# A change to a kernel

A Trainium2 kernel in Tile. Each change is traced through the code before it is run; then its result is given, and at the end why.

## The inputs

From the reference program:

~~~python
D_MODEL = 1024
BATCH = 1
SEQ = 512
DEPTH = 2
GRID_W = 64
CTX_LEN = 256
HEAD_DIM = 64
SCALE = HEAD_DIM ** -0.5
ROPE_HALF = HEAD_DIM // 2
ROPE_FREQS = HEAD_DIM // 4
ROPE_THETA = 10000.0
Q_BLOCK = 128
A_HEADS = 8
A_KV_HEADS = 2
B_HEADS = 8
B_KV_HEADS = 2
WINDOW = 128
C_HEADS = 8
NA_ROWS = 8
NA_COLS = 16
D_HEADS = 8
DECAY_LORA = 64
ICLR_LORA = 64
GATE_LORA = 128
GN_EPS = 64e-5
RMS_EPS = 1e-6
NEG_INF = -1e30
FFN_HIDDEN = -(-8 * D_MODEL // (3 * 256)) * 256
A_Q = A_HEADS * HEAD_DIM
A_KV = A_KV_HEADS * HEAD_DIM
B_Q = B_HEADS * HEAD_DIM
B_KV = B_KV_HEADS * HEAD_DIM
C_W = C_HEADS * HEAD_DIM
D_W = D_HEADS * HEAD_DIM
EVEN_WIDTHS = (A_Q, A_KV, A_KV, B_Q, B_KV, B_KV)
EVEN_IN = A_Q + 2 * A_KV + B_Q + 2 * B_KV
EVEN_MIX = A_Q + B_Q
D_SHIFT_W = 3 * D_W + DECAY_LORA + ICLR_LORA + GATE_LORA
ODD_IN = 3 * C_W + D_SHIFT_W
ODD_MIX = C_W + D_W
N_EVEN = (DEPTH + 1) // 2
N_ODD = DEPTH // 2
_first_inputs = first_inputs
_narrow_inputs = first_inputs
N_MOD = 6
def setup_inputs(seed=0):
    out = dict(first_inputs(seed))
    for name, value in second_inputs(seed + 1).items():
        if name != "x":
            out[name + "_2"] = value
    return out
def setup_inputs(seed=0):
    import zlib
    import numpy as np
    out = dict(_drawn_inputs(seed))
    spreads = {}
    factors = {'rpb_c': 3.354, 'ln_x_b': 2.758, 'norm_g_2': 3.632, 'ssd_conv_b_2': 7.589, 'ssd_d_2': 8.0}
    for name, (base, spread) in spreads.items():
        noise = np.random.default_rng([zlib.crc32(name.encode()), seed]).standard_normal(out[name].shape)
        drawn = base * np.exp(spread * noise) if base else spread * noise
        out[name] = jnp.asarray(drawn.astype(out[name].dtype))
    for name, factor in factors.items():
        out[name] = (out[name] * factor).astype(out[name].dtype)
    return out
~~~

## The kernel

This version passes the check below. Parts that the changes do not touch are left out, as marked.

~~~python
from contextlib import ExitStack
import numpy as np
import concourse.bacc as bacc
import concourse.bass as bass
import concourse.tile as tile
from concourse import bass_utils, mybir
F32 = mybir.dt.float32
F32R = mybir.dt.float32r
AF = mybir.ActivationFunctionType
ALU = mybir.AluOpType
AX = mybir.AxisListType
PSUM = bass.MemoryType.PSUM
P = 128
D = 1024
# ... lines 15 to 35 left out
def _consts():
# ... lines 37 to 66 left out
    return [{k: c[k] for k in ks.split()} for ks in
# ... lines 68 to 116 left out
def pack(i):
# ... lines 118 to 167 left out
    k_, v_, lr_, q_, r_, u_, g_ = np.split(w, [256, 768, 800, 1056, 1568, 2080], axis=1)
# ... lines 169 to 186 left out
    vs["cb"] = _cols(a["ssd_conv_b_2"][0])
# ... lines 188 to 202 left out
    after = iter(())
# ... lines 204 to 220 left out
    run(base)
class Prog:
    def pool(self, es, name, bufs, side="left", **k):
        return es.enter_context(self.tc.tile_pool(name=name, bufs=bufs, side=side, reuse_waits="tile", **k))
    def __init__(self, tc, aps, off, es):
        self.tc, self.nc, self.a = tc, tc.nc, aps
        nc = self.nc
        self.big = self.pool(es, "big", 1)
        self.off, self.at = off, {}
        for n in ("vecs", "consts"):
            self.load_c(n, self.big)
        xx = self.big.tile([P, KD * T], F32, name="x")
        self.x = {0: xx[:, :KD * TX].rearrange("p (k t) -> p k t", k=KD), TX: xx[:, KD * TX:].rearrange("p (k t) -> p k t", k=KD)}
        self.fill_q = []
        self.acc = self.big.tile([P, T], F32, name="acc")
        self.summed, self.fold = set(), None
    def xs(self, k, seg):
        t0, n = seg
        return self.x[TX][:, k, t0 - TX:t0 - TX + n] if t0 >= TX else self.x[0][:, k, t0:t0 + n]
    def load_c(self, name, pool):
        t = pool.tile(list(self.a[name].shape), F32, name=name)
        self.nc.sync.dma_start(out=t, in_=self.a[name])
        for k, (o, n) in self.off[name].items():
            self.at[k] = t[:, o:o + n]
    def v(self, name):
        return self.at[name]
    c = v
    def bank(self, n=512, rows=P):
        return self.ps.tile([P, 512], F32, tag="mm", name="mm")[:rows, :n]
    def bank2(self):
        return self.ps2.tile([P, 1024], F32, tag="s2", name="s2")
    def psum(self, es, **bufs):
        self.ps = self.pool(es, "ps", bufs["mm"], space=PSUM)
        if "s2" in bufs:
            self.ps2 = self.pool(es, "ps2", bufs["s2"], space=PSUM)
        if "tp" in bufs:
            self.pst = self.pool(es, "pst", bufs["tp"], space=PSUM)
    def weights(self, side):
        self.wes = ExitStack()
        self.wp = self.pool(self.wes, "wp", 2, side)
    def sbuf(self, es, side="left"):
        self.wk = self.pool(es, "wk", 2, side)
    def bank_t(self):
        return self.pst.tile([P, 512], F32, tag="tp", name="tp")
    def split(self, hi, lo, src):
        self.nc.scalar.copy(hi, src)
        self.nc.vector.tensor_tensor(out=lo, in0=src, in1=hi.bitcast(F32), op=ALU.subtract)
    def load_w(self, dr, kt, n=P, split=1):
        nc = self.nc
        w = self.wp.tile([P, kt, n], F32, tag="w", name="w")
        nc.sync.dma_start(out=w if split == 1 else w.rearrange("p (m k) n -> p m k n", m=split), in_=dr)
        hi = self.wp.tile([P, kt, n], F32R, tag="whi", name="whi")
        lo = self.wp.tile([P, kt, n], F32R, tag="wlo", name="wlo")
        self.split(hi, lo, w)
        return hi, lo
    def mm3(self, outs, w, acts, kt):
        nc = self.nc
        whi, wlo = w
        for k in range(kt):
            s, e = k == 0, k == kt - 1
            for o, (ah, al) in zip(outs, acts):
                nc.tensor.matmul(o, whi(k), ah(k), start=s, stop=False)
            for o, (ah, al) in zip(outs, acts):
                nc.tensor.matmul(o, whi(k), al(k), start=False, stop=False)
            for o, (ah, al) in zip(outs, acts):
                nc.tensor.matmul(o, wlo(k), ah(k), start=False, stop=e)
    def dense(self, dr, kt, act, segs):
        hi, lo = self.load_w(dr, kt)
# ... lines 289 to 349 left out
    def mod_dots(self, blk, l, out, pool):
# ... lines 351 to 354 left out
        cb = pool.tile([P, 2, D], F32, name="cb")
        nc.sync.dma_start(out=cb, in_=self.a[f"cv_{blk}"].rearrange("i d -> (i d)").partition_broadcast(P))
# ... lines 357 to 361 left out
        def step(n):
            if n == 0:
                load(0)
                self.tc.keep_in_program_order(nc.scalar.activation(out=cb, in_=cb, func=AF.Silu))
            for j in (2 * n, 2 * n + 1):
                load(j + 1)
                w = loaded.pop(j)
                for i in range(2):
                    t = pool.tile([P, D], F32, tag="wdot", name="wdot")
                    dot = nc.vector.scalar_tensor_tensor(out=t, in0=w, scalar=1.0, in1=cb[:, i], op0=ALU.mult, op1=ALU.mult,
# ... lines 372 to 374 left out
            nc.vector.tensor_tensor(out=o, in0=o, in1=bm[:, 2 * n:2 * n + 2].unsqueeze(2).to_broadcast([P, 2, 2]), op=ALU.add)
        return [lambda n=n: step(n) for n in range(24)]
    def mod_chunks(self, st, out):
# ... lines 378 to 380 left out
        def step(n, bufs=None):
# ... lines 382 to 389 left out
            nc.scalar.copy(e, ps[:, 0:256])
            pt = self.bank_t()
            for j in range(2):
                nc.tensor.transpose(pt[:, 128 * j:128 * j + 128], e[:, 128 * j:128 * j + 128], self.c("ident"))
            o = out[:, 2 * n:2 * n + 2, :]
            nc.vector.tensor_reduce(out=o, in_=pt[:, 0:256].rearrange("p (j g r) -> p j r g", j=2, g=4)[:, :, 0:2, :],
                                    op=ALU.add, axis=AX.X)
            nc.vector.tensor_tensor(out=o, in0=o, in1=bm[:, 2 * n:2 * n + 2].unsqueeze(2).to_broadcast([P, 2, 2]),
                                    op=ALU.add)
        return [lambda *b, n=n: step(n, *b) for n in range(24)]
    def fill(self, n):
        for _ in range(min(n, len(self.fill_q))):
            self.fill_q.pop(0)()
    def gain(self, name, mod, i0, out=None, at=slice(0, KD)):
        g = out if out is not None else self.big.tile([P, KD, 2], F32, tag="gains", name=f"gs_{name}", bufs=2)
        self.nc.vector.scalar_tensor_tensor(out=g[:, at], in0=mod[:, i0:i0 + 8][:, at], scalar=1.0,
                                            in1=self.v(name)[:, at].unsqueeze(2).to_broadcast([P, at.stop - at.start, 2]),
# ... lines 407 to 437 left out
    def rsqrt(self, ps, n):
        nc = self.nc
        r = self.wk.tile([P, TX], F32, tag="rs", name="rs")[:, :n]
        nc.scalar.activation(out=r, in_=ps, func=AF.Ln, bias=self.c("eps"))
        nc.scalar.activation(out=r, in_=r, func=AF.Exp, scale=-0.5)
        return r
    def norm_steps(self, hi, lo, segs, gs, mod, i_sh, cm=False, rstd=None, by_seg=True):
# ... lines 445 to 454 left out
    def norm_tile(self, hi, lo, k, seg, r, base, gs, mod, i_sh, cm):
# ... lines 456 to 467 left out
        nc.scalar.activation(out=h, in_=t, func=AF.Identity, bias=sh)
        nc.vector.scalar_tensor_tensor(out=pv(lo[:, k, at]), in0=t, scalar=sh, in1=h.bitcast(F32), op0=ALU.add, op1=ALU.subtract)
    def final(self, name, out=None):
        nc = self.nc
        with ExitStack() as es:
            self.psum(es, mm=2)
# ... lines 474 to 489 left out
    def squares(self, m, segs, pss):
# ... lines 491 to 496 left out
        for acc, g, pss in todo:
            for seg, ps in zip(segs, pss):
                at = acc[:, seg[0]:seg[0] + seg[1]]
                nc.scalar.activation(out=ps if m else at, in_=self.xs(m, seg), func=AF.Square, scale=g)
# ... lines 501 to 506 left out
    def folded(self, gs):
# ... lines 508 to 514 left out
        def rstd(seg):
# ... lines 516 to 524 left out
            nc.scalar.activation(out=la, in_=ps[0], func=AF.Ln, bias=self.c("eps"))
            nc.scalar.activation(out=w, in_=la, func=AF.Exp, scale=-1.0)
            nc.vector.tensor_tensor(out=w, in0=w, in1=ps[1], op=ALU.mult)
            nc.scalar.activation(out=w, in_=w, func=AF.Ln, bias=self.c("eps"))
            nc.vector.tensor_tensor(out=w, in0=w, in1=la, op=ALU.add)
            nc.scalar.activation(out=w, in_=w, func=AF.Exp, scale=-0.5)
            nc.scalar.activation(out=r, in_=la, func=AF.Exp, scale=-0.5)
# ... lines 532 to 539 left out
    def ffn(self, blk, l, mod, gs, segs, first, last, ahead=None):
# ... lines 541 to 544 left out
        with ExitStack() as es:
            self.psum(es, mm=8)
# ... lines 547 to 555 left out
            if ahead:
                self.fill_q = self.mod_dots(*ahead, hp)
            j0 = 0
            for nj in (8, 7, 7):
                ah = hp.tile([P, 8, nt], F32R, tag="ah", name="ah")
                al = hp.tile([P, 8, nt], F32R, tag="al", name="al")
                for j in range(nj):
# ... lines 563 to 567 left out
                    for (t0, n), g_, u_ in zip(loc if j0 + j else first, pg, pu):
# ... lines 569 to 571 left out
                        self.split(ah[:, j, t0:t0 + n], al[:, j, t0:t0 + n], g)
# ... lines 573 to 582 left out
            assert not self.fill_q
# ... lines 584 to 597 left out
    def evac(self, out, pss, segs):
        for ps, (t0, n) in zip(pss, segs):
            self.nc.scalar.copy(out[:, t0:t0 + n], ps)
# ... lines 601 to 610 left out
    def stack_q(self, src, pool, n=T):
        nc = self.nc
        res = []
        for h in range(2):
            a, b = 64 * h, 64 - 64 * h
            st = pool.tile([P, n], F32R, tag=f"qst{h}", name="qst")
            nc.scalar.copy(st[a:a + 64, :n], src[a:a + 64, :n])
            nc.vector.tensor_tensor(out=st[b:b + 64, :n], in0=src[a:a + 64, :n], in1=st[a:a + 64, :n].bitcast(F32),
                                    op=ALU.subtract)
            res.append(st)
        return res
    def stack_k(self, src, h, pool, n=T, tag="kst"):
        nc = self.nc
        a, b = 64 * h, 64 - 64 * h
        hi = pool.tile([P, T], F32R, tag=f"{tag}h{h}", name="ksth")
        lo = pool.tile([P, T], F32R, tag=f"{tag}l{h}", name="kstl")
        s = src[a:a + 64, :n]
        nc.scalar.copy(hi[a:a + 64, :n], s)
        nc.scalar.copy(hi[b:b + 64, :n], s)
        for o in (a, b):
            nc.vector.tensor_tensor(out=lo[o:o + 64, :n], in0=s, in1=hi[a:a + 64, :n].bitcast(F32), op=ALU.subtract)
# ... lines 632 to 634 left out
        hi, lo = kst
# ... lines 636 to 641 left out
    def softmax(self, S, n, pool, scale, sink=None):
        nc = self.nc
        st = pool.tile([P, 4], F32, tag="st", name="st", bufs=8)
        m, nm, l, e = (st[:, i:i + 1] for i in range(4))
        nc.vector.tensor_reduce(out=m, in_=S, op=ALU.max, axis=AX.X)
        if sink is None:
            nc.vector.tensor_scalar(out=nm, in0=m, scalar1=-scale, scalar2=None, op0=ALU.mult)
        else:
            nc.vector.tensor_scalar(out=nm, in0=m, scalar1=-scale, scalar2=sink[1], op0=ALU.mult, op1=ALU.min)
            nc.scalar.activation(out=e, in_=sink[0], func=AF.Exp, bias=nm)
        p = pool.tile([P, T], F32, tag="p", name="p", bufs=3)[:, :n]
        nc.scalar.activation(out=p, in_=S, func=AF.Exp, bias=nm, scale=scale, accum_out=l)
# ... lines 654 to 658 left out
    def attend(self, units, keys, first, third, pool, background, n=12):
# ... lines 660 to 662 left out
        for i in range(nu + 3):
# ... lines 664 to 670 left out
            if 0 <= v < nu:
                u, p = pend.pop(0)
                pt, halves = self.transpose_p(p, keys(u) * P, pool, v)
# ... lines 674 to 681 left out
            if 0 <= v < nu:
                pts.append(pt)
# ... lines 684 to 687 left out
    def transpose_p(self, p, n, pool, eng):
        kt = n // P
        pt = pool.tile([P, 6, P], F32, tag="pt", name="pt", bufs=3)[:, :kt]
        return pt, self.transpose_steps(p, kt, pt, eng)
    def transpose_steps(self, p, kt, pt, eng):
        nc = self.nc
        for i, k0 in enumerate(range(0, kt, 3)):
# ... lines 695 to 698 left out
            src = ps[:, :w * P].rearrange("p (k q) -> p k q", q=P)
            if (eng + i) % 2 == 0:
                nc.scalar.copy(pt[:, k0:k0 + w], src)
            else:
                nc.vector.tensor_copy(pt[:, k0:k0 + w], src)
# ... lines 704 to 709 left out
    def even(self, mod, gs, begin):
        nc, a = self.nc, self.a
        segs = (SEG_X, SEG_C)
        with ExitStack() as es:
            pool = lambda name, bufs: self.pool(es, name, bufs)
            e2 = ExitStack()
            self.psum(e2, mm=2, s2=2, tp=1)
            psy = self.pool(e2, "psy", 1, space=PSUM)
# ... lines 718 to 750 left out
            def done_v(hf, pv):
                v = ep.tile([P, T], F32, tag="qn", name="v")
                yield from self.evac(v, pv, segs)
                for i in range(2):
                    pt = self.bank_t()
                    for j in range(3):
                        nc.tensor.transpose(pt[:, j * P:j * P + P], v[:, (3 * i + j) * P:(3 * i + j + 1) * P], self.c("ident"))
                    nc.vector.tensor_copy(vt[:, 3 * i:3 * i + 3, 128 * hf:128 * hf + 128], pt[:, 0:384].rearrange("p (k q) -> p k q", q=P))
# ... lines 759 to 792 left out
            def third(u, pts):
# ... lines 794 to 801 left out
                if b == nb - 1:
                    nc.scalar.copy(y[:, 4 * att + qt, half * TX:half * TX + nb * P], yp[:, :nb * P])
# ... lines 804 to 827 left out
            self.fill(len(self.fill_q))
            yh = ep.tile([P, KD, T], F32R, tag="ehi", name="yh")
            yl = ep.tile([P, KD, T], F32R, tag="elo", name="yl")
            for k in range(KD):
                for t0, n in segs:
                    self.split(yh[:, k, t0:t0 + n], yl[:, k, t0:t0 + n], y[:, k, t0:t0 + n])
            e2.close()
            self.psum(es, mm=8)
# ... lines 836 to 838 left out
    def odd(self, mod, gs):
        nc, a = self.nc, self.a
        with ExitStack() as outer:
            dp = self.pool(outer, "oddd", 1, space=bass.MemoryType.DRAM)
            R = dict(y=self.x[TX].rearrange("p k t -> p (k t)").rearrange("p (g t) -> p g t", g=4))
            with ExitStack() as es:
# ... lines 845 to 848 left out
                with ExitStack() as e2:
                    self.psum(e2, mm=2, s2=2, tp=1)
                    psy = self.pool(e2, "psy", 1, space=PSUM)
# ... lines 852 to 864 left out
                for nm, shape in (("bo", [P, 4, TX]), ("gt", [P, 4, TX]), ("r", [P, 4, TX]), ("v", [P, 4, TX]), ("k", [P, 4, T]), ("kap", [P, 4, T]), ("vtok", [T, 512])):
                    R[nm] = dp.tile(shape, F32, name=f"{nm}_d")
                with ExitStack() as e2:
                    self.psum(e2, mm=6, tp=2)
                    self.rwkv_inputs(R, hi, lo)
                    self.fill(len(self.fill_q))
            self.wes.close()
            self.wp = self.pool(outer, "wp", 3, "right")
            self.rwkv(R, mod, outer, inner)
    def neighbourhood(self, yc, hi, lo, psy):
        nc, a = self.nc, self.a
        win = a["wo_in"]
        with ExitStack() as es:
# ... lines 878 to 894 left out
            def done_v(p, po):
# ... lines 896 to 905 left out
                bias = []
# ... lines 907 to 921 left out
            def first(u):
                p, m, h = u
                kst, qst, vt, bias = ready[p]
# ... lines 925 to 953 left out
    def rwkv_inputs(self, R, hi, lo):
        nc, a = self.nc, self.a
        both = (SEG_X, SEG_C)
        with ExitStack() as es:
# ... lines 958 to 1068 left out
            def values(p):
                def done(po):
# ... lines 1071 to 1075 left out
                    for i in range(2):
                        pt = self.bank_t()
# ... lines 1078 to 1086 left out
    def rwkv(self, R, mod, outer, inner):
# ... lines 1088 to 1090 left out
        with ExitStack() as es:
# ... lines 1092 to 1125 left out
            def turn(ps, src):
                for j in range(2):
                    nc.tensor.transpose(ps[:, P * j:P * j + P], src[:, 2 * j:2 * j + 2].rearrange("p g t -> p (g t)"), ident)
# ... lines 1129 to 1133 left out
            def pre(d, i):
# ... lines 1135 to 1146 left out
                if (d, g) not in ths:
                    b0 = base(2 * g)
                    th = up.tile([P, 2, 4, P], F32, tag="th", name="th")
                    for q, rhs in ((0, R["ru"]), (1, R["ra"])):
# ... lines 1151 to 1154 left out
                        nc.scalar.activation(out=th[:, q], in_=ps.rearrange("p (q t) -> p q t", q=4), func=AF.Tanh, scale=0.5)
# ... lines 1156 to 1164 left out
                nc.vector.tensor_tensor(out=ld, in0=L, in1=ld, op=ALU.subtract)
                E = up.tile([P, 4, 2, 64], F32, tag="E", name="E", bufs=3)
                e0, e1 = E[:, :, 0], E[:, :, 1]
                nc.scalar.activation(out=e0, in_=ld, func=AF.Exp)
                nc.scalar.activation(out=em, in_=L, func=AF.Exp, scale=-1.0)
                gc = up.tile([P, 4], F32, tag="gc", name="gc", bufs=4)
                nc.scalar.activation(out=gc, in_=L[:, :, 63 if d == 0 else 0], func=AF.Exp)
# ... lines 1172 to 1174 left out
                nc.vector.scalar_tensor_tensor(out=kd, in0=av, scalar=-1.0,
                                               in1=self.v("k_a").unsqueeze(2).to_broadcast([P, 4, 64]),
# ... lines 1177 to 1185 left out
                if isx:
                    nc.scalar.activation(out=e1, in_=L, func=AF.Exp)
# ... lines 1188 to 1194 left out
                nc.scalar.copy(A, stack(ps))
# ... lines 1196 to 1199 left out
                nc.vector.tensor_tensor(out=X, in0=i64, in1=X, op=ALU.subtract)
                expand(bx, X, (nc.scalar, nc.scalar))
                yield
                def inverse_t():
# ... lines 1204 to 1206 left out
                    nc.scalar.copy(Ti, stack(ps))
# ... lines 1208 to 1215 left out
                if isx:
                    u.update(rk=bd("rk"), rb=bd("rb"))
# ... lines 1218 to 1222 left out
                    for h in range(2):
                        nc.vector.tensor_tensor(out=on(u["rb"], h), in0=ps[HALF[h]], in1=mask(d, 7)[HALF[h]], op=ALU.mult)
                yield
                if i < 11:
# ... lines 1227 to 1229 left out
                    nc.scalar.copy(u["kt"], stack(ps))
# ... lines 1231 to 1234 left out
                    nc.scalar.copy(u["bt"], ps)
                yield
                for l in range(1, 6):
# ... lines 1238 to 1249 left out
                    nc.vector.tensor_tensor(out=blk(X), in0=blk(X), in1=blk(stack(pd)), op=ALU.subtract)
                    if l < 5:
                        for h in range(2):
                            nc.scalar.copy(blk(on(bx, h)), blk(X[HALF[h]]))
# ... lines 1254 to 1271 left out
            def serial(d, i):
# ... lines 1273 to 1279 left out
                nc.scalar.activation(out=on(r1, 0), in_=stack(p1)[HALF[0]], func=AF.Copy, scale=-1.0)
# ... lines 1281 to 1285 left out
                nc.scalar.copy(un, stack(p2))
                yield
                if i < 11:
# ... lines 1289 to 1296 left out
                    gcb = u["gc"].unsqueeze(2).to_broadcast([P, 4, 64])
# ... lines 1298 to 1305 left out
                if isx:
                    py = pb()
                    prod(py, (N, u["b1"]), (u["vs"], u["rk"]), (un, u["rb"]))
                    c = ci - 4
                    yy = y[:, :, 64 * c:64 * c + 64]
                    if (c < 4) == (d == 0):
                        nc.scalar.copy(yy, stack(py))
# ... lines 1313 to 1319 left out
            def others():
                yh, yl = parts()
                for k in range(4):
                    t = self.wp.tile([P, 4, P], F32, tag="w", name="yck").rearrange("p k t -> p (k t)")
                    nc.sync.dma_start(out=t, in_=R["yc"][:, k])
                    self.split(yh[:, k], yl[:, k], t)
                    yield
                yield from self.odd_out(0, yh, yl, mod)
            def readout(cols, yh, yl):
                of = lambda t_: t_.rearrange("p (n t) -> p n t", t=P)[:, cols]
                for g in range(4):
                    bo, gt, rs, sq = (sm(nm).rearrange("p (n q) t -> p n (q t)", n=2) for nm in ("kx", "kk", "L", "em"))
# ... lines 1332 to 1340 left out
                    nc.scalar.activation(out=rs, in_=pv, func=AF.Ln, bias=self.c("gneps"))
                    nc.scalar.activation(out=rs, in_=rs, func=AF.Exp, scale=-0.5)
# ... lines 1343 to 1345 left out
                    self.split(of(yh[:, g]), of(yl[:, g]), rs)
# ... lines 1347 to 1367 left out
        with ExitStack() as es:
            self.psum(es, mm=8)
# ... lines 1370 to 1379 left out
    def two_halves(self, name, m, k0):
        w = self.load_w(self.a[name][m:m + 2][:, :, k0:k0 + 4].rearrange("m p k n -> p m k n"), KD, split=2)
# ... lines 1382 to 1399 left out
    def ab(self, mod, gs):
        nc, a = self.nc, self.a
        segs = (SEG_X, SEG_C)
        with ExitStack() as es:
            gp = self.pool(es, "abg", 1)
            t = lambda shape, nm, dt=F32: gp.tile([P] + shape, dt, name=nm)
# ... lines 1406 to 1408 left out
            with ExitStack() as e2:
                self.psum(e2, mm=6, tp=2)
                hp = self.pool(e2, "abh", 1, "right")
# ... lines 1412 to 1434 left out
                def plain(j, dst, scale=1.0):
                    def done(po):
                        for o, (t0, n) in zip(po, segs):
                            nc.scalar.activation(out=dst[:, t0:t0 + n], in_=o, func=AF.Copy, scale=scale)
                        yield
                    return dense(j, done)
                with ExitStack() as e3:
# ... lines 1442 to 1449 left out
                    def values(h):
                        def done(po):
                            v = mp.tile([P, T], F32, tag="gu", name="gv", bufs=2)
                            for o, (t0, n) in zip(po, segs):
                                nc.scalar.copy(v[:, t0:t0 + n], o)
                            for _ in range(3):
                                yield
                            for i in range(2):
                                pt = self.bank_t()
                                for j in range(3):
                                    nc.tensor.transpose(pt[:, j * P:j * P + P], v[:, (3 * i + j) * P:(3 * i + j + 1) * P],
                                                        self.c("ident"))
                                nc.vector.tensor_copy(G["vt"][:, 3 * i:3 * i + 3, h], pt[:, 0:384].rearrange("p (k q) -> p k q", q=P))
                                yield
                        return dense(12 + h, done)
                    def norm_v():
                        st = mp.tile([P, 6, 6], F32, name="bst")
                        mv = mp.tile([P, 6, 2], F32, name="bmv")
                        for i in range(6):
                            pt = self.bank_t()
                            for j in range(4):
                                nc.tensor.transpose(pt[:, j * P:j * P + P], gf[:, j, i * P:i * P + P], self.c("ident"))
                            nc.vector.bn_stats(out=st[:, i], in_=pt)
                            nc.vector.bn_aggr(out=mv[:, i], in_=st[:, i])
                            nc.scalar.copy(vn[:, i], pt)
# ... lines 1475 to 1477 left out
                        nc.scalar.activation(out=rs, in_=rs, func=AF.Ln, bias=self.c("eps"))
                        nc.scalar.activation(out=rs, in_=rs, func=AF.Exp, scale=-0.5)
                        for i in range(6):
                            nc.vector.tensor_scalar(out=vn[:, i], in0=vn[:, i], scalar1=mv[:, i, 0:1], scalar2=mv[:, i, 1:2],
                                                    op0=ALU.subtract, op1=ALU.mult)
                            nc.gpsimd.tensor_tensor(out=vn[:, i], in0=vn[:, i], in1=vng, op=ALU.mult)
                            yield
                    def gated(g):
                        def done(po):
# ... lines 1487 to 1489 left out
                            for t0, n in segs:
# ... lines 1491 to 1496 left out
                                nc.vector.tensor_tensor(out=by(s), in0=by(ps),
                                                        in1=spb[:, g].unsqueeze(1).to_broadcast([P, n // P, P]), op=ALU.add)
                                nc.vector.tensor_tensor(out=s, in0=s, in1=u[:, t0:t0 + n], op=ALU.mult)
                                self.split(yh[:, g, t0:t0 + n], yl[:, g, t0:t0 + n], s)
# ... lines 1501 to 1514 left out
            with ExitStack() as e2:
                self.psum(e2, mm=3, tp=3)
                gla["rest"](e2)
                weave(self.out_half("wa_out", 4, (yh, yl), segs, mod), gla["work"](), 0.8)
            self.psum(es, mm=6, tp=2)
# ... lines 1520 to 1522 left out
            for k in range(4):
                for t0, n in segs:
                    self.split(zh[:, k, t0:t0 + n], zl[:, k, t0:t0 + n], G["r"][:, k, t0:t0 + n])
            run(self.out_half("wa_out", 0, (zh, zl), segs, mod, True, 0, KD - 2))
            self.last_pair(self.two_halves("wa_out", KD - 2, 0), 4, (zh, zl), segs, mod, 16)
    def gla_tools(self, G, U, es):
# ... lines 1529 to 1535 left out
        ch = lambda t_: t_.rearrange("p (c t) -> p c t", t=64)
        pools = {0: self.pool(es, "glu0", 1)}
        def prep(p):
            if p == 0:
                self.lnexp()
            for d in range(2):
                gb = self.v("gateb")[:, 2 * d + p:2 * d + p + 1]
                t_ = lambda nm: up.tile([P, T], F32, tag=nm, name=nm)
                e, m, b = t_("e"), t_("m"), t_("b")
                for t0, n in segs:
# ... lines 1546 to 1548 left out
                    nc.scalar.activation(out=e[:, at], in_=ps, func=AF.Abs, bias=gb)
                    nc.vector.tensor_scalar(out=m[:, at], in0=ps, scalar1=gb, scalar2=0.0, op0=ALU.add, op1=ALU.min)
                yield
                nc.scalar.activation(out=e, in_=e, func=AF.Exp, scale=-1.0)
                nc.scalar.activation(out=e, in_=e, func=AF.Ln, bias=1.0)
                nc.vector.tensor_tensor(out=m, in0=m, in1=e, op=ALU.subtract)
                rv = (lambda t_: t_) if d == 0 else (lambda t_: t_[:, ::-1])
                nc.vector.tensor_tensor_scan(out=rv(b), data0=self.c("scan"), data1=rv(m), initial=0.0, op0=ALU.mult, op1=ALU.add)
                last = ch(b)[:, :, 63 if d == 0 else 0]
                yield
                u = {nm: pools[p].tile([P] + shape, F32, name=f"{nm}{d}{p}")
                     for nm, shape in (("qd", [T]), ("kn", [T]), ("kt", [6, P]), ("gl", [12]))}
                nc.scalar.activation(out=u["gl"], in_=last, func=AF.Exp, scale=1.0 / 16)
                nc.vector.tensor_tensor(out=ch(m), in0=last.unsqueeze(2).to_broadcast([P, 12, 64]), in1=ch(b), op=ALU.subtract)
                nc.scalar.activation(out=m, in_=m, func=AF.Exp, scale=1.0 / 16)
                nc.scalar.activation(out=u["kn"], in_=b, func=AF.Exp, scale=-1.0 / 16)
# ... lines 1565 to 1567 left out
                nc.scalar.activation(out=u["qd"], in_=b, func=AF.Exp, scale=1.0 / 16)
                nc.vector.tensor_tensor(out=u["qd"], in0=u["qd"], in1=G["q"][:, p], op=ALU.mult)
                yield
                for i in range(2):
                    pt = self.bank_t()
                    for j in range(3):
                        nc.tensor.transpose(pt[:, j * P:j * P + P], m[:, (3 * i + j) * P:(3 * i + j + 1) * P], ident)
                    nc.scalar.copy(u["kt"][:, 3 * i:3 * i + 3], pt[:, 0:384].rearrange("p (k q) -> p k q", q=P))
                    yield
                U[d, p] = u
        def rest(e2):
            pools[1] = self.pool(e2, "glu1", 1)
            pools["s"] = self.pool(e2, "gls", 1)
            pools["t"] = self.pool(e2, "glt", 2)
            pools["ps"] = self.pool(e2, "gps", 2, space=PSUM)
# ... lines 1583 to 1606 left out
        def group(i0, p):
            tp = pools["t"]
            chunks = [(i, e) for i in range(2) for e in range(2)]
            parts = []
            for h in range(2):
# ... lines 1612 to 1619 left out
                s2 = tp.tile([P, 2, 2, 64], F32, tag=f"s2{h}", name="s2")
                nc.vector.tensor_tensor(out=s2, in0=ps, op=ALU.mult,
                                        in1=self.c("tri").rearrange("p (d l) -> p d l", d=2).unsqueeze(2).to_broadcast([P, 2, 2, 64]))
# ... lines 1623 to 1646 left out
            sq = tp.tile([P, 2, 2, P], F32, tag="osq", name="osq")
            st = tp.tile([P, 4], F32, tag="ost", name="ost")
# ... lines 1649 to 1651 left out
            nc.scalar.activation(out=st, in_=st, func=AF.Ln, scale=1.0 / P, bias=self.c("eps"))
            nc.scalar.activation(out=st, in_=st, func=AF.Exp, scale=-0.5)
            for h, po in enumerate(pos):
                nc.vector.tensor_tensor(out=sq[:, h], in0=po, in1=st[:, 2 * h:2 * h + 2].unsqueeze(2).to_broadcast([P, 2, P]),
# ... lines 1656 to 1659 left out
            pt = self.bank_t()
            for h in range(2):
                for i in range(2):
                    nc.tensor.transpose(pt[:, (2 * h + i) * P:(2 * h + i + 1) * P], sq[:, h, i], ident)
            for h in range(2):
                hd = 2 * p + h
                y = G["r"][:, hd, i0 * P:i0 * P + 256]
                nc.vector.scalar_tensor_tensor(out=y, in0=pt[:, 256 * h:256 * h + 256], scalar=self.v("glag")[:, hd:hd + 1], in1=y,
# ... lines 1668 to 1690 left out
    def ssd_dt(self, n, ps, tmp, pool, Z):
# ... lines 1692 to 1694 left out
        nc.scalar.copy(raw, ps)
        yield
        pt = self.bank_t()
        for c in range(nk):
            nc.tensor.transpose(pt[:, c * P:c * P + P], raw[:, c * P:c * P + P], self.c("ident"))
        t_ = lambda nm: pool.tile([P, nk, 64], F32, name=nm)
        row = lambda nm: self.v(nm).unsqueeze(1).to_broadcast([P, nk, 64])
# ... lines 1702 to 1704 left out
        nc.vector.tensor_tensor(out=z, in0=pt[:, :n].rearrange("p (c j) -> p c j", c=nk)[:, :, 0:64], in1=row("dtb"), op=ALU.add)
        nc.scalar.activation(out=e, in_=z, func=AF.Abs)
        nc.scalar.activation(out=e, in_=e, func=AF.Exp, scale=-1.0)
        ea = pool.tile([P, 64], F32, name="eal")
        nc.scalar.activation(out=ea, in_=self.v("alog"), func=AF.Exp)
# ... lines 1710 to 1720 left out
        nc.vector.scalar_tensor_tensor(out=dta, in0=dt, scalar=-1.0, in1=ea.unsqueeze(1).to_broadcast([P, nk, 64]),
                                       op0=ALU.mult, op1=ALU.mult)
        yield
        yield
        Z.update(dt=dt, ac=t_("ac"), dtw=t_("dtw"), ed=t_("ed"))
        for nm, m0, m1 in (("dtw", "su", "sl"), ("ed", "ones", "ones"), ("ac", "tu", "tl")):
            ps = self.bank_t()
            for c in range(nk):
                for d, m in ((0, m0), (1, m1)):
                    o = 64 * c + 32 * d
# ... lines 1731 to 1737 stand in the diff
        nc.vector.tensor_tensor(out=Z["dtw"], in0=Z["dtw"], in1=dt, op=ALU.mult)
        pt = self.bank_t()
        for c in range(nk):
            nc.tensor.transpose(pt[0:64, c * P:c * P + P], Z["ac"][:, c], self.c("ident"))
        act = tmp[0:64, 0]
        nc.vector.tensor_copy(act, pt[0:64, :n])
        if "acd" in Z:
            nc.sync.dma_start(out=Z["acd"].rearrange("c j t -> j c t"), in_=act.rearrange("j (c t) -> j c t", c=nk))
    def ssd_conv(self, j, ps, n, pool, bufs, dst):
        nc = self.nc
        w = lambda t: self.v("cw")[:, 24 * t + j:24 * t + j + 1]
        pc = bufs[self.nconv % 2]
        self.nconv += 1
        nc.scalar.copy(pc[:, 2:n + 2], ps)
        acc = pool.tile([P, n], F32, tag="cva", name="cva", bufs=2)
        nc.scalar.activation(out=acc, in_=ps, func=AF.Identity, scale=w(2), bias=self.v("cb")[:, j:j + 1])
        for t in (0, 1, 3, 4):
            nc.vector.scalar_tensor_tensor(out=acc, in0=pc[:, t:t + n], scalar=w(t), in1=acc, op0=ALU.mult, op1=ALU.add)
        th = pc[:, 2:n + 2]
        nc.scalar.activation(out=th, in_=acc, func=AF.Tanh)
        nc.vector.scalar_tensor_tensor(out=dst, in0=th, scalar=1.0, in1=acc, op0=ALU.add, op1=ALU.mult)
    def ssd_part(self, n, hi, lo, sp, R):
# ... lines 1760 to 1768 left out
        hb = lambda nm, c, d, g: R[nm][:, c, 32 * d + 8 * g:32 * d + 8 * g + 8].unsqueeze(2).to_broadcast([P, 8, 64])
        tl = lambda nm, shape, bufs: sp.tile([P] + shape, F32, tag=nm, name=nm, bufs=bufs)
        def dense(j, done):
            return self.dense_steps(a["ws_in"][j], KD, (hi, lo), ((0, n),), lambda po: done(po[0]))
        def tokens(src, dst):
            pt = self.bank_t()
            for c in range(nk):
                nc.tensor.transpose(pt[:, c * P:c * P + P], src[:, c * P:c * P + P], self.c("ident"))
            nc.scalar.copy(dst, pt[:, :n].rearrange("p (c j) -> p c j", c=nk))
        def prep(g, r):
            def feature(nm, j):
                def done(ps):
                    r[nm] = tl(nm, [n], 1 if nm == "B" else 2)
                    self.ssd_conv(j, ps, n, sp, cbuf, r[nm])
                    yield
                    if nm == "B":
# ... lines 1785 to 1789 left out
            def inner(i):
                def done(ps):
# ... lines 1792 to 1800 left out
                    if full:
                        nc.scalar.activation(out=x, in_=x, func=AF.Copy, scale=self.v("dskip")[:, 4 * g + i:4 * g + i + 1])
# ... lines 1803 to 1812 left out
        def state(r, c, old, dst, psum, xw):
            ps = psum()
            nc.tensor.matmul(ps, r["Bt"][:, c], xw, start=True, stop=True)
            if old is None:
                nc.scalar.copy(dst, ps)
# ... lines 1818 to 1820 left out
    def ssd(self, mod, gs):
        nc, a = self.nc, self.a
        zbuf = self.x[TX].rearrange("p k t -> p (k t)").rearrange("p (i t) -> p i t", i=4)
        with ExitStack() as es:
            dp = self.pool(es, "ssdd", 1, space=bass.MemoryType.DRAM)
            states = dp.tile([2, 4, P, 512], F32, name="sst")
            acd = dp.tile([4, 64, P], F32, name="acd")
            hp = self.pool(es, "ssdh", 1)
            self.load_c("c_ssd", hp)
            self.load_c("v_ssd", hp)
            for nm in ("cw", "cb"):
                nc.vector.tensor_scalar(out=self.v(nm), in0=self.v(nm), scalar1=0.5, scalar2=None, op0=ALU.mult)
            hi = hp.tile([P, KD, TX], F32R, name="shi")
            lo = hp.tile([P, KD, TX], F32R, name="slo")
            with ExitStack() as e2:
                self.sbuf(e2)
                self.psum(e2, mm=2, tp=2)
                sp = self.pool(e2, "ssdc", 1)
                chi = sp.tile([P, KD, TC], F32R, name="chi")
                clo = sp.tile([P, KD, TC], F32R, name="clo")
                run(self.norm_steps(chi, clo, (SEG_C,), gs, mod, 0))
                norm = self.norm_steps(hi, lo, (SEG_X,), gs, mod, 0, cm=True)
                self.ssd_context(chi, clo, states, sp, e2, norm)
                run(norm)
            self.ssd_tokens(hi, lo, states, acd, zbuf, mod, es)
    def ssd_context(self, hi, lo, states, sp, es, other):
        nc = self.nc
        R = {}
        psg = self.pool(es, "psseg", 2, space=PSUM)
        dense, prep, weigh, decay, state, tl = self.ssd_part(TC, hi, lo, sp, R)
        tmp = sp.tile([P, 4, TC], F32, name="dtmp")
        dts = dense(24, lambda ps: self.ssd_dt(TC, ps, tmp, sp, R))
        rs = [{} for _ in range(4)]
        run(chain([dts] + prep(0, rs[0])))
        psum = lambda: psg.tile([P, 512], F32, tag="seg", name="seg")
        for g in range(4):
            def work():
                for d in range(2):
# ... lines 1859 to 1861 left out
                    state(rs[g], d, None, S, psum, xw[0])
# ... lines 1863 to 1865 left out
                    state(rs[g], 1 - d, old, S2, psum, xw[1])
# ... lines 1867 to 1871 left out
    def ssd_tokens(self, hi, lo, states, acd, zbuf, mod, es):
# ... lines 1873 to 1875 left out
        self.psum(es, mm=2, tp=2)
        psg = self.pool(es, "psseg", 2, space=PSUM)
        psy = self.pool(es, "psy", 2, space=PSUM)
        psum = lambda: psg.tile([P, 512], F32, tag="seg", name="seg")
        R = dict(acd=acd)
# ... lines 1881 to 1885 left out
        def zs(g):
            def one(i):
                def done(ps):
                    z = zbuf[:, i]
                    nc.scalar.activation(out=z, in_=ps, func=AF.Tanh, scale=0.5)
# ... lines 1891 to 1908 left out
        def tail(g, r, t0, n):
# ... lines 1910 to 1924 left out
            nc.scalar.activation(out=q, in_=ps, func=AF.Ln, scale=float(D // 512), bias=self.c("eps"))
            nc.scalar.activation(out=q, in_=q, func=AF.Exp, scale=-0.5)
# ... lines 1927 to 1929 left out
            for i in range(4):
# ... lines 1931 to 1933 left out
                nc.scalar.copy(h, y[:, i])
                nc.vector.tensor_tensor(out=r["yl"][:, i, tt], in0=y[:, i], in1=h.bitcast(F32), op=ALU.subtract)
            yield
        def math(g, r, before, first):
# ... lines 1938 to 1941 left out
            ps = psum()
# ... lines 1943 to 1945 left out
            cb = []
            for d, m in ((0, "tu"), (1, "tl")):
                t_ = tl(f"cb{d}", [nk, P], 1)
                nc.vector.tensor_tensor(out=t_, in0=ps.rearrange("p (c t) -> p c t", c=nk),
                                        in1=self.c(m).unsqueeze(1).to_broadcast([P, nk, P]), op=ALU.mult)
                cb.append(t_)
            units = [(c if d == 0 else nk - 1 - c, d) for c in range(nk) for d in range(2)]
            loaded, made = {}, {}
            def load(u):
                c, d = u
                rb = tl("rb", [8, P], 3)
                j0 = 32 * d + 8 * g
                nc.sync.dma_start(out=rb, in_=acd[c, j0:j0 + 8].rearrange("j t -> (j t)").partition_broadcast(P))
                loaded[u] = rb
            def elementwise(u):
# ... lines 1961 to 1973 stand in the diff
                hb = R["dt"][:, c, 32 * d + 8 * g:32 * d + 8 * g + 8].unsqueeze(2).to_broadcast([P, 8, 64])
                nc.gpsimd.tensor_tensor(out=v8(x), in0=v8(r["xt"][:, c]), in1=hb, op=ALU.mult)
                made[u] = rb, ch, x
            yield
            yield from before
            load(units[0])
            load(units[1])
            elementwise(units[0])
            yield
            yield
            for i, u in enumerate(units):
# ... lines 1985 to 1994 left out
                M, ch, x = made.pop(u)
                y = psy.tile([P, 4, P], F32, tag="y", name="y")
                for q in range(4):
                    for w, rhs in ((x, M), (S[d], ch)):
# ... lines 1999 to 2004 left out
                if more:
                    S2 = tl(f"S{d}", [512], 2)
                    state(r, c, old, S2, psum, xw)
# ... lines 2008 to 2016 left out
        before = iter(())
# ... lines 2018 to 2024 left out
def program(tc, aps, off, parts=("L0", "L1", "M0", "M1")):
    nc = tc.nc
    with ExitStack() as es:
# ... lines 2028 to 2035 left out
        def gains(blk, l):
            if (blk, l) not in mods:
                with ExitStack() as e2:
                    K.sbuf(e2)
                    K.fill_q = K.mod_dots(*ahead(blk, l), K.pool(e2, "dots", 1))
# ... lines 2041 to 2043 left out
        if "L0" in parts:
            mod = K.big.tile([P, 48, 2], F32, tag="mod", name="mod_1_0", bufs=2)
            g1 = K.big.tile([P, KD, 2], F32, tag="gains", name="gs_first", bufs=2)
            def begin(pool):
                K.fill_q = K.mod_chunks(K.mod_start(pool), mod)
                first = [K.fill_q[j + 4 * i] for j in range(4) for i in range(2)]
                del K.fill_q[:8]
# ... lines 2051 to 2097 left out
~~~

## The check

Each version is built for the chip and then run in the instruction-level simulator with its race detector on. The run must end, and the outputs must be finite and agree with the reference within bounds. A version can fail by a data race, a semaphore race, a deadlock, NaN or inf, wrong values, a read of memory that it has not written, or a refusal by the build. The simulator fills memory that was never written with NaN and refuses most reads of bytes that still belong to an earlier tile. Tile gives a tile its slot at its first write; tiles of one tag take their slots in the order in which the code first writes them, while other ready work may be reordered; a deadlock over slots is found when the kernel is built. The race detector takes semaphore waits and drains, with what follows from them, as order. Queue order serves between TensorE's matmuls and transposes, except in the row-tile case below; on another engine it does not order a compute instruction's write after an earlier compute instruction's read, whatever the distance. It also counts as data races, when nothing orders them, two engines on one PSUM bank and 32-partition quadrant, reads included; two matmuls from different row tiles of one tiling mode into one bank and quadrant; and two Pool instructions in which different Q7 cores both read or both write the same 16 partitions, the cores being counted from each operand's start partition. A wait on an engine's compute instruction covers its earlier compute instructions. Most reads of SBUF or PSUM bytes last written under another tensor's name are refused, padding included.

## Change 1, to the kernel above

~~~diff
--- before.py
+++ after.py
@@ -1731,7 +1731,7 @@
                     nc.tensor.matmul(ps[:, o:o + 32], self.c(m), dta[:, c, 32 * d:32 * d + 32], start=True, stop=True)
             src = ps[:, :64 * nk].rearrange("p (c j) -> p c j", c=nk)
             if nm == "ac":
-                nc.scalar.copy(Z[nm], src)
+                nc.scalar.activation(out=Z[nm], in_=src, func=AF.Copy, scale=-1.0)
             else:
                 nc.scalar.activation(out=Z[nm], in_=src, func=AF.Exp, scale=float(D) if nm == "ed" else 1.0)
             yield
@@ -1961,13 +1961,12 @@
                 c, d = u
                 rb = loaded.pop(u)
                 ch = tl("ch", [8, P], 2)
-                nc.scalar.activation(out=ch, in_=rb, func=AF.Exp)
+                nc.scalar.activation(out=ch, in_=rb, func=AF.Exp, scale=-1.0)
                 for h in range(8):
                     j = 32 * d + 8 * g + h
-                    nc.vector.tensor_scalar(out=rb[:, h], in0=rb[:, h], scalar1=R["ac"][:, c, j:j + 1], scalar2=0.0,
-                                            op0=ALU.subtract, op1=ALU.min)
-                nc.scalar.activation(out=rb, in_=rb, func=AF.Exp)
-                nc.vector.tensor_tensor(out=rb, in0=rb, in1=cb[d][:, c].unsqueeze(1).to_broadcast([P, 8, P]), op=ALU.mult)
+                    nc.scalar.activation(out=rb[:, h], in_=rb[:, h], func=AF.Exp, scale=-1.0, bias=R["ac"][:, c, j:j + 1])
+                nc.vector.scalar_tensor_tensor(out=rb, in0=rb, scalar=1.0, op0=ALU.min, op1=ALU.mult,
+                                               in1=cb[d][:, c].unsqueeze(1).to_broadcast([P, 8, P]))
                 nc.vector.tensor_tensor(out=ch, in0=ch, in1=r["C"][:, c * P:c * P + P].unsqueeze(1).to_broadcast([P, 8, P]),
                                         op=ALU.mult)
                 x = tl("xdt", [512], 2)
~~~

### Trace

1. The diff, hunk by hunk.
   - `ssd_dt`: the evacuation of the "ac" sums from PSUM into `Z["ac"]` changes from a ScalarE copy to `AF.Copy` with `scale=-1.0`. Same bank, tile and shape `[P, nk, 64]`.
   - `elementwise`: `ch` (tag "ch", `[P, 8, 128]`) is now exp of `-rb`.
   - Eight VectorE subtract-and-min instructions plus one whole-tile Exp become eight ScalarE Exps on `rb[:, h]`, with bias `R["ac"][:, c, j:j+1]`.
   - The multiply by `cb[d]` becomes `scalar_tensor_tensor` with min against 1.0 first. No new tile, tag or semaphore.

2. Does every printed reader of `Z["ac"]` follow the flipped sign? Call the old value a; the tile now holds -a. The transpose `nc.tensor.transpose(pt[0:64, ...], Z["ac"][:, c], ...)` carries -a through `act` into `acd`, and `rb` is a broadcast load of that. Then `ch = exp(-1*(-a_t)) = exp(a_t)`, as before. The row Exp gives `exp(-(-a_t) + (-a_s)) = exp(a_t - a_s)`. The signs agree. `ed` and `dtw` come from their own matmuls and stay as they were. Lines of `ssd_part` that could read `ac` are left out.

3. Are indices and operands legal? For d=0, g=0 the columns j run 0..7; for d=1, g=1 they run 40..47; for d=1, g=3 they run 56..63, all inside 64. The bias is a `[128,1]` fp32 SBUF operand, which the Trainium skill's ScalarE page allows alongside an immediate scale. `rb[:, h]` is `[128,128]` in SBUF. The VectorE instruction has two SBUF inputs, both starting at partition 0, and an immediate scalar. Nothing is refused here.

4. Could the ordering of `rb` break? `ch` reads all of `rb`, then ScalarE overwrites `rb[:, 0]`. Formerly VectorE made that overwrite. Both accesses go through the tile's own access pattern, so Tile records the write after the read and emits the dependency; the following VectorE instruction likewise depends on all eight writes. Each `rb[:, h]` is read and written by one instruction over identical elements. Slots are unchanged: `load` first writes "rb" at the same places, with three buffers. No race or cycle follows.

5. Is min after Exp equivalent to min before it? Exp is monotone, so `min(exp(x), 1) = exp(min(x, 0))` in exact arithmetic. Wanted positions have x at or below 0. Masked positions have x above 0 and are multiplied by a zero in `cb`; with the clamp at 1 the product is 0. The end value agrees, even if Exp returned infinity, since min(inf, 1) = 1.

6. How large can x be before the clamp? `dta = dt * (-1) * ea`, with `ea = exp(alog)`, so `dta` is negative, and "ac" sums it over a 128-token chunk. For the forward direction at t=0, s=127, x is the sum of 127 values of `dt * ea`. fp32 Exp exceeds its range near x = 88.7, which a mean `dt * ea` of about 0.70 reaches. A softplus at zero is 0.69, with `ea` = 1 giving about 88; a step of 0.1 with decay 16 gives 1.6 and x near 203. The inputs' `alog` and `dtb` draws are not printed, so the value cannot be formed. There are 64 head-direction columns and several chunks, and one column above 0.70 suffices.

7. What did the removed lines do about this? `op0=ALU.subtract, op1=ALU.min` with 0.0 kept each Exp argument at or below 0, so no infinity could be written. The new Exp has no such bound: `rb[:, h]` may hold +inf in SBUF until the following VectorE instruction reads it. `ch` stays safe, as its argument a_t is at or below 0. The output itself would remain finite; an infinity met on the way would be the failure.

8. Weighing. Signs, shapes, operands and order close. The riskiest new access is the Exp into `rb[:, h]` at masked positions: the clamp that bounded its argument now comes one instruction later. With plausible decays over 128 tokens the sum passes 88.7 in some head, so an infinity on the way is the likeliest first fault. It is not certain, because the draws are not printed; if it stays finite, or is not counted before the clamp, the version should agree with the reference.

Verdict before the run: it produces NaN or inf (chance of passing: 42 in 100).

### Result

The version produced NaN or inf.

~~~text
NonfiniteError: dt.float32@rb_29765_set:[[1024, 128], [1, 128]]_acted has 4384 nonfinite elements, 26.7578125%
~~~

## Trying a fix

Steps 6 and 7 found it: the unbounded Exp into `rb[:, h]`. The message's 4384 nonfinite elements are 26.7578% of one 128 by 128 slice of `rb`, row step 1024. A repair must bound the argument before Exp; one `max` against "ac" serves all eight heads.

~~~diff
--- before.py
+++ after.py
@@ -1963,4 +1963,6 @@
                 ch = tl("ch", [8, P], 2)
                 nc.scalar.activation(out=ch, in_=rb, func=AF.Exp, scale=-1.0)
+                j0 = 32 * d + 8 * g
+                nc.vector.tensor_tensor(out=rb, in0=rb, in1=R["ac"][:, c, j0:j0 + 8].unsqueeze(2).to_broadcast([P, 8, P]), op=ALU.max)
                 for h in range(8):
                     j = 32 * d + 8 * g + h
~~~

`rb` and "ac" both hold negated sums, so after `max` the argument `-rb + ac` is at most 0 and Exp stays near or below 1. Wanted positions keep their values; masked ones still meet zeros in `cb`. Tile orders the in-place `max` after the `ch` read and before the eight Exps, with no new tile. The remaining risk is a left-out reader of "ac" with the old sign, or a wrong value that the infinity hid. Chance of passing: 88 in 100.

The patched version passed the check.

The pass confirms that bounding the argument before Exp removes the infinity and that the values agree with the reference; the patched version was not run on a chip. It is a cure: the new `max` waits only on accesses of `rb` and "ac" that need that order. It gives back one VectorE instruction over `rb` per unit, and leaves the later `op0=ALU.min` with nothing to clamp beyond rounding of Exp near 1.

## Why change 1 failed

The deciding rule is the check's: outputs and what an activation writes on the way must hold no inf, and a later instruction that would remove it comes too late. Before the change, `op0=ALU.subtract, op1=ALU.min` with 0.0 protected these lines ahead of Exp.

On a chip (not run), min(inf, 1) is 1 and the masked `cb` entry is 0, so by the code the result should stay right; likely only the checker objects.

The trace in hindsight. The forecast was right, and step 7 decided it. Step 6 recounts: 127 times 0.70 is 88.9, and 127 times 1.6 is 203. It rested on unprinted draws, as it said, and on left-out lines for `dt`, which it did not say. The result settles both doubts of step 8: the draws do overflow, and an infinity counts before the clamp reads it. Step 5's algebra still holds for the final value, which the failing run never reached; the patched version bounds the argument first and passed with the signs of step 2 unchanged.

To carry over. When a clamp is moved from before an Exp to after it, show that the Exp's argument stays in range over masked positions too, and bound it first where it may not, since this check refuses an infinity even where a later min and a zero mask would remove it.
